# A change to a kernel

A Trainium2 kernel in raw Bass for eight cores. Each change is traced through the code before it is run; then its result is given, and at the end why.

## The inputs

From the reference program:

~~~python
D_MODEL = 1024
BATCH = 8
SEQ = 2048
DEPTH = 2
DEC_BATCH = 128
DEC_SEQ = 8
PAST_LEN = 16384
PAGE_SIZE = 128
GLA_HEADS = 4
GLA_KEY_DIM = D_MODEL // 2
GLA_VAL_DIM = D_MODEL
GLA_HEAD_K = GLA_KEY_DIM // GLA_HEADS
GLA_HEAD_V = GLA_VAL_DIM // GLA_HEADS
GLA_GATE_RANK = 16
GLA_GATE_NORMALIZER = 16.0
GLA_CHUNK = 64
POOL_WIDTH = D_MODEL // 2
POOL_WINDOWS = (2, 4, 8, 16)
POOL_GROUPS = 4
POOL_GROUP_DIM = POOL_WIDTH // POOL_GROUPS
POOL_HIST = 15
SG_WIDTH = D_MODEL // 2
SG_GROUPS = 4
SG_GROUP_DIM = SG_WIDTH // SG_GROUPS
SG_CHUNK = 128
N_BRANCHES = 3
D_FF = 4 * D_MODEL
EPS = 1e-6
SPLIT_SIZES = (GLA_KEY_DIM, GLA_KEY_DIM, GLA_VAL_DIM, GLA_VAL_DIM, GLA_GATE_RANK,
               POOL_WIDTH, SG_WIDTH, SG_WIDTH, N_BRANCHES * D_MODEL)
IN_COLS = 2 * GLA_KEY_DIM + 2 * GLA_VAL_DIM + GLA_GATE_RANK + POOL_WIDTH + 2 * SG_WIDTH + N_BRANCHES * D_MODEL
kernel_name = "hybrid_gla_pool_sgmlp_decode_step"
def setup_inputs(seed: int = 0) -> dict:
    key = jax.random.key(seed)
    ks = jax.random.split(key, 24)
    f32 = jnp.float32
    def nrm(k, shape, scale):
        return jax.random.normal(k, shape, f32) * scale
    return {
        "x_prompt": nrm(ks[0], (BATCH, SEQ, D_MODEL), 1.0),
        "x_sample": nrm(ks[1], (DEC_BATCH, DEC_SEQ, D_MODEL), 1.0),
        "state_gla": nrm(ks[2], (DEPTH, DEC_BATCH, GLA_HEADS, GLA_HEAD_K, GLA_HEAD_V), 1.0),
        "state_pool": nrm(ks[3], (DEPTH, DEC_BATCH, POOL_HIST, POOL_WIDTH), 1.0),
        "norm_mix": 1.0 + nrm(ks[4], (DEPTH, D_MODEL), 0.02),
        "w_in": nrm(ks[5], (DEPTH, D_MODEL, IN_COLS), D_MODEL ** -0.5),
        "w_gk2": nrm(ks[6], (DEPTH, GLA_GATE_RANK, GLA_KEY_DIM), GLA_GATE_RANK ** -0.5),
        "b_gk": nrm(ks[7], (DEPTH, GLA_KEY_DIM), 0.01),
        "gla_norm": 1.0 + nrm(ks[8], (DEPTH, GLA_HEAD_V), 0.02),
        "w_pool_mix": nrm(ks[9], (DEPTH, POOL_GROUPS, POOL_GROUP_DIM, POOL_GROUP_DIM), POOL_GROUP_DIM ** -0.5),
        "pool_scale": 1.0 + nrm(ks[10], (DEPTH, POOL_WIDTH), 0.02),
        "w_spatial": nrm(ks[11], (DEPTH, SG_GROUPS, SG_CHUNK, SG_CHUNK), SG_CHUNK ** -0.5),
        "b_spatial": 1.0 + nrm(ks[12], (DEPTH, SG_GROUPS, SG_CHUNK), 0.02),
        "w_br_a": nrm(ks[13], (DEPTH, GLA_VAL_DIM, D_MODEL), GLA_VAL_DIM ** -0.5),
        "w_br_b": nrm(ks[14], (DEPTH, POOL_WIDTH, D_MODEL), POOL_WIDTH ** -0.5),
        "w_br_c": nrm(ks[15], (DEPTH, SG_WIDTH, D_MODEL), SG_WIDTH ** -0.5),
        "w_out": nrm(ks[16], (DEPTH, D_MODEL, D_MODEL), D_MODEL ** -0.5),
        "norm_ffn": 1.0 + nrm(ks[17], (DEPTH, D_MODEL), 0.02),
        "w_ff1": nrm(ks[18], (DEPTH, D_MODEL, D_FF), D_MODEL ** -0.5),
        "w_ff2": nrm(ks[19], (DEPTH, D_FF, D_MODEL), D_FF ** -0.5),
        "norm_final": 1.0 + nrm(ks[20], (D_MODEL,), 0.02),
    }
~~~

## The kernel

This version passes the check below. Parts that the changes do not touch are left out, as marked.

~~~python
import numpy as np
import concourse.bass as bass
import concourse.mybir as mybir
from concourse.bass_utils import run_bass_kernel_spmd
F32 = mybir.dt.float32
BF16 = mybir.dt.bfloat16
AF = mybir.ActivationFunctionType
ALU = mybir.AluOpType
NCORES = 8
D = 1024
KT = 8
SEQ = 2048
DEPTH = 2
NSEQ_S = 16
LS = 8
# ... lines 16 to 18 left out
NSLOT = 7
WINDOWS = (2, 4, 8, 16)
NTILE = 17
NB = 4
T = 512
S = "S"
QSCALE = 128.0 ** -0.5
V_GLAN, V_BGK, V_PSC = 0, 4, 12
# ... lines 27 to 40 left out
def gla_main(l, b):
# ... lines 42 to 46 left out
    g = [("go", l, b, m) for m in range(8)]
    if b == 0:
        return [("vS", l, 0), v[0], v[1], ("glrS", l), ("glr", l, b), v[2], ("gateS", l), gate[0], v[3], ("gatexS", l), gx[0], gate[1], ("vS", l, 1), v[4], gx[1],
                v[5], v[6], v[7], ("kS", l), k[0], ("qS", l), q[0], gate[2], k[1], gx[2], q[1], gate[3], k[2], gx[3], q[2], k[3], q[3],
                ("goS", l, 0), g[0], g[1], g[2], ("sp1", l), g[3], ("goS", l, 1), g[4], ("sp2", l), g[5], ("prep", l), g[6], ("sp3", l, 0), g[7]]
# ... lines 52 to 68 stand in the diff
        if hp:
            out.append([("sp3", l, 1)])
# ... lines 71 to 98 stand in the diff
    out, n, left = [], 0, list(extra)
    for st in main:
        out.append(st)
        if st[0] in HEAVY:
            if n >= start and (n - start) % every == 0 and left:
                out += left.pop(0)
            n += 1
    for piece in left:
        out += piece
    return out
def timetable():
# ... lines 110 to 119 stand in the diff
        if l == 0:
# ... lines 121 to 137 stand in the diff
                if b == S:
                    for pi in range(3):
                        out += [("gtS", l, hf, pi), ("brS", l, hf, pi)]
                    continue
                for pi in range(3):
                    for m4 in range(4):
                        out += [("gt", l, hf, b, pi, m4), ("br", l, hf, b, pi, m4)]
                        if n == 0 and pi == 0:
# ... lines 146 to 156 stand in the diff
            if n < len(ffn):
                s, b = ffn[n]
                if b == S:
                    out += [("upS", l, s, 0), ("upS", l, s, 1)]
                else:
                    for m in range(KT):
                        out.append(("up", l, s, b, m))
                        if back and m in (2, 5):
                            out.append(back.pop(0))
            if n > 0:
                s, b = ffn[n - 1]
                for t in tiles(b):
                    out += [("dn", l, s, t, 0), ("dn", l, s, t, 1)]
# ... lines 170 to 181 stand in the diff
        self.eng = eng
        self.past = {}
    def wait_ge(self, sem, value):
        if value > self.past.get(id(sem), 0):
            self.eng.wait_ge(sem, value)
            self.past[id(sem)] = value
def build(counted):
    nc = bass.Bass("TRN2", target_bir_lowering=False)
    TT = timetable()
    def din(name, shape, dt=F32):
        return nc.dram_tensor(name, list(shape), dt, kind="ExternalInput").ap()
    def dout(name, shape):
        return nc.dram_tensor(name, list(shape), F32, kind="ExternalOutput").ap()
    def dtmp(name, shape, dt):
        return nc.dram_tensor(name, list(shape), dt, kind="Internal").ap()
# ... lines 197 to 213 left out
    vecs = din("vecs", [128, 20])
# ... lines 215 to 243 left out
    def sig(name, *key, by=1):
        total[name] = total.get(name, 0) + by
        value[(name,) + key] = total[name]
        return sem_of(name), by
    def at(name, *key):
        return sem_of(name), (0 if counted is None else counted["value"][(name,) + key])
# ... lines 250 to 253 left out
    def full(key):
        k, n = where(key)
        return sem_of("full%d" % k), n + 1
    def free(key):
        k, n = where(key)
        bank_frees[k] += 1
        return sem_of("free%d" % k), 1
    def freed(key):
        k, n = where(key)
        return sem_of("free%d" % k), n + 1
    def sbc(name, shape, dt=F32):
        return nc.alloc_sbuf_tensor(name, list(shape), dt)
    ps = nc.alloc_psum_tensor("ps", [128, 8, 512], F32)
    def bank(key):
        return ps[:, where(key)[0], :]
    vec_t = sbc("vec_t", [128, 20])
# ... lines 270 to 289 left out
    ssq = [sbc("ssq%d" % i, [128, 1]) for i in range(8)]
    wn = sbc("wn", [128, D])
# ... lines 292 to 294 left out
    W = RW + NSLOT * 8 * KB
    END = nc.sbuf_usable_end // 32 * 32
    assert W + 101 * KB <= END, (W + 101 * KB, END)
    def sba(name, shape, dt, kb):
        return nc.alloc_sbuf_tensor_at(name, list(shape), dt, offset=W + int(kb * KB))
    hnS = nc.alloc_sbuf_tensor_at("hnS", [128, KT, 128], BF16, offset=X0)
# ... lines 301 to 306 stand in the diff
        if t == 0:
            return hnS[:, :, :]
# ... lines 309 to 314 left out
    go = [sba("go%d" % p, [128, KT, T], BF16, (53, 16)[p]) for p in range(2)]
# ... lines 316 to 320 left out
    Sb = [sba("Sb%d" % h, [128, 256], BF16, 65 + 0.5 * h) for h in range(4)]
    sqg = [sba("sqg%d" % i, [128, 2, 128], BF16, 67 + i) for i in range(2)]
    tmp4 = [sba("tmp4_%d" % i, [128, 4, 128], F32, 69 + 2 * i) for i in range(2)]
    rsg = [sba("rsg%d" % i, [128, 256], F32, 73 + i) for i in range(2)]
# ... lines 325 to 334 left out
    goS = sba("goS", [128, KT, 128], BF16, 94)
# ... lines 336 to 338 left out
    sqgS = sba("sqgS", [128, 2, 128], BF16, 67.5)
    rsgS = sba("rsgS", [128, 256], F32, 85)
# ... lines 341 to 343 left out
    OBC = [sba("OBC%d" % i, [128, KT, T], BF16, (37, 0)[i]) for i in range(2)]
    vtk = sba("vtk", [128, 4, 512], BF16, 45)
    hst = sba("hst", [128, 2, 512], F32, 49)
    xfS = sba("xfS", [128, 4, NSEQ_S, 23], F32, 53)
# ... lines 348 to 351 left out
    OBS = sba("OBS", [128, KT, 128], BF16, 98)
# ... lines 353 to 355 left out
    sg = [sba("sg%d" % i, [128, T], F32, 85 + 2 * i) for i in range(2)]
# ... lines 357 to 361 left out
    hx = [sba("hx%d" % i, [128, D], BF16, (58, 24)[i]) for i in range(2)]
# ... lines 363 to 398 left out
    def pe_program():
# ... lines 400 to 420 left out
        def normed(stage, l, b):
# ... lines 422 to 435 left out
        def token_major(key, banks, w, rows_, kts=KT):
# ... lines 437 to 443 left out
        for st in TT:
# ... lines 445 to 456 left out
            elif kind == "T":
# ... lines 458 to 461 left out
                rows_ = {"i": xn, "o": hx, "f": fx}[stage][t % 2]
# ... lines 463 to 568 left out
            elif kind == "sp3":
                _, l, hp = st
# ... lines 571 to 580 left out
            elif kind == "smp":
                _, l, u = st
                hp, i = u // NSEQ_S, u % NSEQ_S
# ... lines 584 to 599 left out
            elif kind == "sN":
                _, l, hp = st
# ... lines 602 to 732 left out
    def act_program():
        act = Seq(nc.scalar)
# ... lines 735 to 740 stand in the diff
                act.wait_ge(*at("one7", 0))
                A(out=ssq[7][:, :], in_=ssq[7][:, :], func=AF.Ln).then_inc(*sig("tab", 0))
                for i in range(2):
                    act.wait_ge(*full(("wn0", 1)))
                    act.wait_ge(*full(("wn0", i)))
                    A(out=wn[:, i * 512:(i + 1) * 512], in_=bank(("wn0", i)), func=AF.Copy).then_inc(*free(("wn0", i)))
            elif kind == "norm":
                _, stage, l, t = st
                s = ssq[t % 8]
                if stage == "i":
                    act.wait_ge(*at("x%d" % (t % NX), t))
                    src, junk = xt[t % NX], xj
                    if t == 7:
                        act.wait_ge(*at("tab", 0))
                elif stage == "o":
                    for hf in range(2):
                        act.wait_ge(*freed(("out", l, t, hf)))
                    src, junk = hB[t], hx[t % 2]
# ... lines 759 to 853 left out
            elif kind == "go":
# ... lines 855 to 860 left out
                A(out=go[b % 2][:, m, :], in_=bank(st), func=AF.Silu).then_inc(*free(st))
            elif kind == "goS":
# ... lines 863 to 866 left out
                act.wait_ge(*full(st))
# ... lines 868 to 880 stand in the diff
                    continue
                act.wait_ge(*freed(("kv", l, t, h2)))
                act.wait_ge(*full(("o", l, t, h2)))
                for i in range(2):
# ... lines 885 to 887 left out
                    A(out=Sb[h][:, :], in_=U[h][:, :], func=AF.Copy, scale=eblP[h][:, t + 1:t + 2]).then_inc(*sig("Sb", l, t, h))
            elif kind in ("N", "sN"):
# ... lines 890 to 902 stand in the diff
                A(out=r[:, :], in_=r[:, :], func=AF.Exp, scale=-0.5).then_inc(*sig("rsg", l, t, h2))
            elif kind == "smp":
# ... lines 905 to 916 stand in the diff
                    act.wait_ge(*at("U", l, 15, h))
                    A(out=U[h][:, :], in_=U[h][:, :], func=AF.Copy, scale=eblP[h][:, 16:17]).then_inc(*sig("ufin", l, h))
# ... lines 919 to 930 stand in the diff
                _, l, b, g = st
                if b == 0:
                    for h in range(4):
                        act.wait_ge(*freed(("q", l, NB - 1, h)))
                        act.wait_ge(*freed(("k", l, NB - 1, h)))
                        act.wait_ge(*at("ebl", l, NB - 1, h))
                else:
                    act.wait_ge(*at("pool", l, b - 1, 3, "end"))
# ... lines 939 to 1013 left out
            elif kind == "fin":
                t = st[1]
                s = ssq[t % 8]
                if t < NTILE - 1:
                    for hf in range(2):
                        act.wait_ge(*freed(("dn", 1, 3, t, hf)))
                    if t >= 8:
                        act.wait_ge(*at("final", t - 8))
                    else:
                        act.wait_ge(*at("normed", "o", 1, NTILE - 1))
                    if t == 0:
                        act.wait_ge(*full(("T", "o", 1, NTILE - 1)))
                    A(out=fj[:, :], in_=hB[t][:, :], func=AF.Square, accum_out=s[:, 0:1]).then_inc(*sig("sumsq", "y", t))
                    act.wait_ge(*at("sumsq", "y", t))
                    A(out=s[:, 0:1], in_=s[:, 0:1], func=AF.Ln, bias=EPS, scale=1.0 / D).then_inc(*sig("lnms", "y", t))
                    act.wait_ge(*at("lnms", "y", t))
# ... lines 1030 to 1036 stand in the diff
                    A(out=fj[:, 512:1024], in_=hB[t][:, 512:1024], func=AF.Square, accum_out=s1[:, 0:1]).then_inc(*sig("sumsq", "y1", t))
                    act.wait_ge(*at("sumsq", "y1", t))
                    act.wait_ge(*at("half", t))
                    A(out=s1[:, 0:1], in_=s1[:, 0:1], func=AF.Ln, bias=s0[:, 0:1], scale=1.0 / D).then_inc(*sig("lnms", "y", t))
                    act.wait_ge(*at("lnms", "y", t))
                    A(out=s1[:, 0:1], in_=s1[:, 0:1], func=AF.Exp, scale=-0.5).then_inc(*sig("rstd", "y", t))
    def dve_program():
        dve = Seq(nc.vector)
        V = nc.vector
# ... lines 1046 to 1050 left out
        def pool_adds(ev, l, key, src, g, nseq, L, dst):
            cur, lo = src, 0
            before = None
            if sums:
                dve.wait_ge(*at(*sums[-1]))
            sums.append((ev, l) + key + ("end",))
            for k, d in enumerate((1, 2, 4, 8)[:g + 1]):
                nx = pt[k % 2][:, 0:nseq * (15 + L)].rearrange("p (i t) -> p i t", i=nseq)
                n_ = 15 + L - lo - d
                if before is not None:
                    dve.wait_ge(*at(ev, l, *key, before))
                V.tensor_tensor(out=nx[:, :, lo + d:15 + L], in0=cur[:, :, lo + d:15 + L], in1=cur[:, :, lo:lo + n_], op=ALU.add).then_inc(*sig(ev, l, *key, k))
                before = k
                cur = nx
# ... lines 1065 to 1070 stand in the diff
        V.tensor_copy(out=ident_bf[:, :], in_=ident[:, :]).then_inc(*sig("identbf", 0))
        V.memset(wglr[:, :, :], 0.0).then_inc(*sig("zero", 0))
# ... lines 1073 to 1078 left out
        dve.wait_ge(*at("rst", 0))
        V.memset(rst[:, 0, 0:512:LS], 0.0).then_inc(*sig("rst", 1))
# ... lines 1081 to 1087 stand in the diff
                    for i in range(2):
                        dve.wait_ge(*freed(("wn0", i)))
                    if t == 2:
                        dve.wait_ge(*at("vecs", 0))
                        V.tensor_scalar(out=nbg[:, :], in0=vec_t[:, V_BGK:V_BGK + 8], scalar1=-1.0, scalar2=None, op0=ALU.mult).then_inc(*sig("nbg", 0))
                elif stage == "o":
                    src, dst = hB[t], hx[t % 2]
                    dve.wait_ge(*at("wn", 2 * l + 1))
                else:
                    src, dst = hB[t], fx[t % 2]
                    dve.wait_ge(*at("wn", 2 * l + 2))
# ... lines 1099 to 1103 left out
                V.scalar_tensor_tensor(out=dst[:, :], in0=src[:, :], scalar=ssq[t % 8][:, 0:1], in1=wn[:, :], op0=ALU.mult, op1=ALU.mult).then_inc(*sig("normed", stage, l, t))
# ... lines 1105 to 1157 left out
            elif kind == "A":
# ... lines 1159 to 1168 left out
                V.tensor_tensor(out=attT[t % 2][:, :, :], in0=bank(("att", l, t)).rearrange("p (h t) -> p h t", h=4),
# ... lines 1170 to 1175 stand in the diff
                    h = 2 * h2 + i
                    if t:
                        dve.wait_ge(*at("Sb", l, t - 1, h))
# ... lines 1179 to 1183 left out
                    z = V.scalar_tensor_tensor(out=U[h][:, :], in0=U[h][:, :], scalar=eblP[h][:, t:t + 1], in1=bank(key)[:, i * 256:(i + 1) * 256],
                                               op0=ALU.mult, op1=ALU.add)
                    if i == 0:
                        z.then_inc(*sig("U", l, t, h))
# ... lines 1188 to 1210 stand in the diff
                dve.wait_ge(*freed(("kS", l)))
                for h in range(4):
                    V.tensor_tensor(out=kd[:, h, :].rearrange("p (i t) -> p i t", t=LS), in0=kqS[:, 1, h, :].rearrange("p (i t) -> p i t", t=LS),
                                    in1=eblS[:, h, :].unsqueeze(2).broadcast_to([128, NSEQ_S, LS]), op=ALU.mult).then_inc(*sig("kd", l, h))
# ... lines 1215 to 1222 left out
            elif kind == "sp3":
                _, l, hp = st
# ... lines 1225 to 1228 left out
            elif kind == "smp":
                _, l, u = st
                hp, i = u // NSEQ_S, u % NSEQ_S
                if u + 1 < 2 * NSEQ_S:
# ... lines 1233 to 1235 left out
                    hp_ = n // NSEQ_S
                    V.tensor_scalar(out=km[n % 2][:, :], in0=ktokS[:, hp_ * 256:(hp_ + 1) * 256], scalar1=mcol[:, n % NSEQ_S:n % NSEQ_S + 1],
                                    scalar2=None, op0=ALU.mult).then_inc(*sig("km", l, n))
                key = ("kvS", l, u)
                dve.wait_ge(*full(key))
                for q in range(2):
                    z = V.scalar_tensor_tensor(out=Sf[u % NSF][:, q, :], in0=Sf[u % NSF][:, q, :], scalar=eblS[:, 2 * hp + q, i:i + 1],
# ... lines 1243 to 1251 stand in the diff
                dve.wait_ge(*at("vecs", 0))
                for g in range(4):
                    V.tensor_scalar(out=wpm[:, g, :], in0=wpm[:, g, :], scalar1=vec_t[:, V_PSC + l * 4 + g:V_PSC + l * 4 + g + 1], scalar2=None,
                                    op0=ALU.mult).then_inc(*sig("wpmS", l, g))
                dve.wait_ge(*at("cm", 0))
                dve.wait_ge(*at("wsT", l))
                V.tensor_tensor(out=wsT[:, :, :], in0=wsT[:, :, :], in1=cm[:, 0, :].unsqueeze(1).broadcast_to([128, 4, 128]), op=ALU.mult).then_inc(*sig("wsTm", l))
                dve.wait_ge(*at("rep", l))
                for g in range(4):
                    V.tensor_tensor(out=wsS[:, g, :].rearrange("p (i t) -> p i t", t=LS), in0=cm[:, 1, :].rearrange("p (i t) -> p i t", t=LS),
# ... lines 1262 to 1281 left out
            elif kind == "pl":
# ... lines 1283 to 1289 left out
                src = xf[:, g, :].unsqueeze(1)
                dst = OBC[b % 2][:, g, :].unsqueeze(1)
                cur, z = pool_adds("pool", l, (b, g), src, g, 1, T, dst)
                z.then_inc(*sig("pool", l, b, g, "end"))
                if b == 0:
                    dve.wait_ge(*at("invc", 0))
                    V.tensor_tensor(out=fix[:, :], in0=cur[:, 0, 15:31], in1=invc[:, g, :], op=ALU.mult).then_inc(*sig("fix", l, g))
# ... lines 1297 to 1310 stand in the diff
                dve.wait_ge(*freed(("uS", l)))
                V.tensor_tensor(out=OBS[:, 4:8, :], in0=bank(st).rearrange("p (g t) -> p g t", g=4), in1=OBS[:, 4:8, :], op=ALU.mult).then_inc(*free(st))
            elif kind == "sg":
# ... lines 1314 to 1318 left out
                V.tensor_tensor(out=uv, in0=bank(st).rearrange("p (g t) -> p g t", g=4), in1=uv, op=ALU.mult).then_inc(*free(st))
# ... lines 1320 to 1366 left out
            elif kind in ("up", "upS"):
# ... lines 1368 to 1379 left out
                else:
# ... lines 1381 to 1386 left out
                    rv = r[:, :].rearrange("p (m t) -> p m t", m=4)
                    V.tensor_tensor(out=aS[:, 4 * i:4 * i + 4, :], in0=rv, in1=rv, op=ALU.mult).then_inc(*sig("aS", l, s, i))
            elif kind == "dn":
# ... lines 1390 to 1393 left out
                if s == 0:
                    dve.wait_ge(*at("normed", "o", l, t))
                dve.wait_ge(*full(st))
                V.tensor_tensor(out=o, in0=o, in1=bank(st), op=ALU.add).then_inc(*free(st))
# ... lines 1398 to 1404 stand in the diff
                if t < NTILE - 1:
                    V.scalar_tensor_tensor(out=hB[t][:, :], in0=hB[t][:, :], scalar=ssq[t % 8][:, 0:1], in1=wn[:, :], op0=ALU.mult, op1=ALU.mult).then_inc(*sig("final", t))
                else:
                    for i in range(2):
                        c = slice(512 * i, 512 * i + 512)
                        V.scalar_tensor_tensor(out=hB[t][:, c], in0=hB[t][:, c], scalar=ssq[1][:, 0:1], in1=wn[:, c], op0=ALU.mult, op1=ALU.mult).then_inc(*sig("finalh", i))
# ... lines 1411 to 1416 stand in the diff
            pos = 0
            for src, kts in chunk_parts(l, nm):
                dst = ring[:, k, pos:pos + kts * 512].rearrange("p (k w) -> p k w", w=512)
                pos += kts * 512
                G.dma_start(out=dst, in_=src).then_inc(*sig("w%d" % k, c, by=16))
        after = {}
        for c, st in last_step.items():
            if c + NSLOT < DEPTH * NCH:
                after.setdefault(st, []).append(c)
        load(0)
        pool.wait_ge(*at("zero", 0))
        G.dma_start(out=wglr[:, :, 0:16], in_=w_glr[0]).then_inc(*sig("wglr", 0, by=16))
        G.dma_start(out=wgk2[:, :], in_=w_gk2[0]).then_inc(*sig("wgk2", 0, by=16))
        for c in range(1, NSLOT):
            load(c)
        for st in TT:
            kind = st[0]
            if kind == "layer":
                l = st[1]
                for h in range(4):
# ... lines 1437 to 1439 left out
                    G.memset(U[h][:, :], 0.0).then_inc(*sig("U0", l, h))
                if l:
                    pool.wait_ge(*full(("glr", l - 1, NB - 1)))
                    G.dma_start(out=wglr[:, :, 0:16], in_=w_glr[l]).then_inc(*sig("wglr", l, by=16))
# ... lines 1444 to 1449 left out
            elif kind == "gatexS":
                l = st[1]
                G.dma_start(out=wpm[:, :, :], in_=w_pmT[l].rearrange("g d c -> d g c")).then_inc(*sig("wpm", l, by=16))
                G.dma_start(out=bsp[0:1, :, :], in_=b_sp[l:l + 1]).then_inc(*sig("bsp", l, by=16))
                G.dma_start(out=bsS[0:1, :, :, :], in_=b_sp[l][:, 0:8].rearrange("(o g) t -> o g t", o=1).unsqueeze(2).broadcast_to([1, 4, NSEQ_S, LS])).then_inc(
                    *sig("bsS", l, by=16))
                G.dma_start(out=wsT[:, :, :], in_=w_spT[l].rearrange("g s t -> s g t")).then_inc(*sig("wsT", l, by=16))
            elif kind == "P":
# ... lines 1458 to 1473 stand in the diff
                    for t_ in (2, 3):
                        pool.wait_ge(*at("hst%d" % t_, 0))
                pool.wait_ge(*at("Sfld0", l, 0))
                G.tensor_copy(out=Sinb[0][:, :, :], in_=Sf[0][:, :, :]).then_inc(*sig("Sinb", l, 0))
            elif kind == "smp":
                _, l, u = st
                n = u + 1
                if n < 2 * NSEQ_S:
# ... lines 1482 to 1488 left out
    def sp_program():
        sp = Seq(nc.sync)
# ... lines 1491 to 1495 left out
        def sf_load(l, u):
            hp, i = u // NSEQ_S, u % NSEQ_S
# ... lines 1498 to 1531 left out
        for st in TT:
# ... lines 1533 to 1554 left out
            elif kind == "smp":
                _, l, u = st
                hp, i = u // NSEQ_S, u % NSEQ_S
# ... lines 1558 to 1577 left out
            elif kind == "phT":
                l = st[1]
                sp.wait_ge(*freed(st))
                dma(out=pool_p[l], in_=xptok[0:15, :]).then_inc(*sig("ppst", l, by=16))
            elif kind == "obst":
                _, l, b = st
                sp.wait_ge(*at("pool", l, b, 3, "end"))
                for j in range(4):
                    sp.wait_ge(*freed(("sg", l, b, j)))
                dma(out=OB_d[b][:, :, :], in_=OBC[b % 2][:, :, :]).then_inc(*sig("OBst%d" % (b % 2), l, b, by=16))
            elif kind == "ufin":
                l = st[1]
# ... lines 1590 to 1595 stand in the diff
                if b == S:
                    branch_load(l, hf, 1)
# ... lines 1598 to 1601 left out
                elif b == 3:
                    if hf == 0:
                        branch_load(l, 1, 0)
                    else:
                        for t in (0, 1):
                            h_load(l, t)
                        sp.wait_ge(*full(("brS", l, 1, 2)))
                        for t in (2, 3):
                            h_load(l, t)
                        sp.wait_ge(*full(("br", l, 1, 2, 2, 3)))
                        for t in (4, 5, 6, 7):
# ... lines 1613 to 1618 stand in the diff
                sp.wait_ge(*full(("br", l, 1, 3, 2, 3)))
                for t in (8, 9, 10, 11):
                    h_load(l, t)
                sp.wait_ge(*at("mg", l, 1, 3, 3))
                for t in (12, 13, 14, 15):
                    h_load(l, t)
            elif kind == "out" and st[2] == 5 and st[3] == 0:
                l = st[1]
                sp.wait_ge(*full(("out", l, 4, 1)))
                h_load(l, 16)
            elif kind == "up" and st[2:] == (0, 0, 7):
                l = st[1]
                sp.wait_ge(*at("normed", "o", l, NTILE - 1))
                dma(out=wn[:, :], in_=nrows[2 * l + 2:2 * l + 3, :].broadcast_to([128, D])).then_inc(*sig("wn", 2 * l + 2, by=16))
            elif kind == "norm" and st[1] == "f":
                _, _, l, t = st
# ... lines 1635 to 1641 stand in the diff
                    dma(out=rows(y_p, y_s, t), in_=hB[t][:, :]).then_inc(*sig("yst", t, by=16))
                else:
                    dst = rows(y_p, y_s, t)
                    for i in range(2):
                        sp.wait_ge(*at("finalh", i))
                        dma(out=dst[:, i * 512:(i + 1) * 512], in_=hB[t][:, i * 512:(i + 1) * 512]).then_inc(*sig("yst", t, i, by=16))
        for name in ("yst", "gpst", "pscopy", "psst", "sgvst", "ppst") + tuple("gst%d" % i for i in range(NSF)):
            sp.wait_ge(sem_of(name), total[name])
# ... lines 1650 to 1657 left out
    _, counted = build(None)
# ... lines 1659 to 1674 left out
def kernel(x_prompt, x_sample, state_gla, state_pool, norm_mix, w_in, w_gk2, b_gk, gla_norm,
# ... lines 1676 to 1681 left out
    vecs = np.zeros((128, 20), np.float32)
# ... lines 1683 to 1702 left out
    xpr, xsm, sg, spl = f(x_prompt), f(x_sample), f(state_gla), f(state_pool)
# ... lines 1704 to 1722 left out
~~~

## The check

Each version is built for the chip and then run in the instruction-level simulator with its race detector on. The run must end, and the outputs must be finite and agree with the reference within bounds. A version can fail by a data race, a semaphore race, a deadlock, NaN or inf, wrong values, a read of memory that it has not written, or a refusal by the build. The simulator fills memory that was never written with NaN and refuses most reads of bytes that still belong to an earlier tile.

## Change 1, to the kernel above

~~~diff
--- before.py
+++ after.py
@@ -52,17 +52,25 @@
     return [("glr", l, b), v[0], gate[0], v[1], gx[0], gate[1], v[2], gx[1]] + v[3:8] + \
            [k[0], q[0], gate[2], k[1], gx[2], q[1], gate[3], k[2], gx[3], q[2], k[3], q[3]] + g
 def scan_pieces(l, b):
+    wide = b + 1 < NB
     out = []
     post = []
     for j in range(4):
         t = 4 * b + j
         out.append([("A", l, t)] + post)
+        if wide:
+            out.append([])
         out.append([("B", l, t, 0)])
         out.append([("Sb", l, t, 0), ("B", l, t, 1)])
-        out.append([("Sb", l, t, 1), ("N", l, t, 0), ("N", l, t, 1)])
-        post = [("P", l, t, 0), ("P", l, t, 1)]
-    out.append(post + [("h4st", l, b)])
-    return out
+        if wide:
+            out.append([("Sb", l, t, 1)])
+            out.append([("N", l, t, 0), ("P", l, t, 0)])
+        else:
+            out.append([("Sb", l, t, 1), ("N", l, t, 0), ("P", l, t, 0)])
+        post = [("N", l, t, 1), ("P", l, t, 1)]
+    if wide:
+        return out[:-1] + [out[-1] + post + [("h4st", l, b)]]
+    return out + [post, [("h4st", l, b), ("ufin", l)]]
 def sample_pieces(l):
     out = []
     for hp in range(2):
@@ -71,28 +79,28 @@
         for i in range(NSEQ_S):
             out.append([("smp", l, hp * NSEQ_S + i)])
         out.append([])
-        out.append([("sN", l, hp)])
-        out.append([("sP", l, hp)])
+        out.append([("sN", l, hp), ("sP", l, hp)])
     return out
 HEAVY = ("v", "k", "q", "go", "xp", "u", "vv")
 def mix_main(l):
-    out = [("hT", l, g) for g in range(4)]
+    out = []
     late = []
     for b in range(NB):
         out.append(("xpre", l, b))
-        if b == 0:
+        out += [("xp", l, b, 0), ("xp", l, b, 1)] + late + [("xp", l, b, 2), ("xp", l, b, 3), ("xpost", l, b)]
+        if b == 1:
             out += [("xpS", l)]
-        out += [("xp", l, b, 0), ("xp", l, b, 1)] + late + [("xp", l, b, 2), ("xp", l, b, 3), ("xpost", l, b)]
-        if b == 0:
-            out += [("uS", l), ("xptT", l)]
         for g in range(4):
             out += [("u", l, b, g), ("pl", l, b, g)]
-        if b == 0:
-            out += [("vvS", l)]
-        out += [("vv", l, b, 0)]
-        if b == 0:
-            out += [("plS", l), ("sgS", l)]
-        out += [("vv", l, b, 1), ("sg", l, b, 0), ("vv", l, b, 2), ("sg", l, b, 1), ("vv", l, b, 3), ("sg", l, b, 2)]
+            if b == 1 and g == 1:
+                out += [("xptT", l)]
+            if b == 2:
+                out += [("plS", l, g)]
+        if b == 1:
+            out += [("hT", l, g) for g in range(4)] + [("uS", l), ("vvS", l)]
+        if b == 2:
+            out += [("sgS", l)]
+        out += [("vv", l, b, 0), ("vv", l, b, 1), ("sg", l, b, 0), ("vv", l, b, 2), ("sg", l, b, 1), ("vv", l, b, 3), ("sg", l, b, 2)]
         late = [("sg", l, b, 3), ("obst", l, b)]
     return out + [("phT", l)], late
 def weave(main, extra, start=0, every=1):
@@ -110,10 +118,7 @@
     out = [("wn0",)]
     pend = None
     for t in range(5):
-        out.append(("norm", "i", 0, t))
-        if t:
-            out.append(("T", "i", 0, t - 1))
-    out.append(("T", "i", 0, 4))
+        out += [("norm", "i", 0, t), ("hx", "i", 0, t), ("T", "i", 0, t)]
     for l in range(DEPTH):
         out.append(("layer", l))
         first = gla_main(l, 0)
@@ -121,17 +126,20 @@
             ins = []
             for t in range(5, NTILE):
                 ins.append([("norm", "i", 0, t)] + ([("T", "i", 0, t - 1)] if t > 5 else []))
-                ins.append([])
-            ins[-1] = [("T", "i", 0, NTILE - 1)]
+                ins.append([("hx", "i", 0, t)])
+            ins.append([("T", "i", 0, NTILE - 1)])
             first = weave(first, ins)
+        else:
+            at_ = [i for i, st in enumerate(first) if st[0] == "v"]
+            first[at_[2]:at_[2]] = [("T", "f", 0, NTILE - 1)]
+            first[at_[0]:at_[0]] = [("T", "f", 0, NTILE - 2)]
         out += first
         rest = []
         for b in range(1, NB):
             rest.append(weave(gla_main(l, b), scan_pieces(l, b - 1)))
-        out += weave([st for part in rest for st in part], sample_pieces(l), 0, 2)
+        out += weave([st for part in rest for st in part], sample_pieces(l), 2, 2)
         mix, late = mix_main(l)
         out += weave(mix, scan_pieces(l, NB - 1))
-        out.append(("ufin", l))
         for hf in range(2):
             for n, b in enumerate((0, S, 1, 2, 3)):
                 out.append(("ld", l, hf, b))
@@ -146,11 +154,13 @@
                             if hf == 0 and m4 == 0:
                                 out += late
                             out.append(("pm", l, hf, m4))
-        order = list(range(NTILE))
-        for i, t in enumerate(order):
+        for t in range(NTILE):
             out += [("out", l, t, 0), ("out", l, t, 1), ("norm", "o", l, t)]
-            if i >= 2:
-                out.append(("T", "o", l, order[i - 2]))
+            if t >= 1:
+                out.append(("hx", "o", l, t - 1))
+            if t >= 2:
+                out.append(("T", "o", l, t - 2))
+        out.append(("hx", "o", l, NTILE - 1))
         back = [("T", "o", l, NTILE - 2), ("T", "o", l, NTILE - 1)]
         ffn = [(s, b) for s in range(4) for b in (S, 0, 1, 2, 3)]
         for n in range(len(ffn) + 1):
@@ -170,12 +180,18 @@
                     if s == 3:
                         if l + 1 < DEPTH:
                             out.append(("norm", "f", l, t))
-                            if t:
-                                out.append(("T", "f", l, t - 1))
+                            if t >= 1:
+                                out.append(("hx", "f", l, t - 1))
+                            if t >= 2:
+                                out.append(("T", "f", l, t - 2))
                         else:
                             out.append(("fin", t))
+                            if t >= 1:
+                                out.append(("finx", t - 1))
         if l + 1 < DEPTH:
-            out.append(("T", "f", l, NTILE - 1))
+            out.append(("hx", "f", l, NTILE - 1))
+        else:
+            out.append(("finx", NTILE - 1))
     return out
 class Seq:
     def __init__(self, eng):
@@ -301,6 +317,7 @@
     hnP = [nc.alloc_sbuf_tensor_at("hnP%d" % b, [128, KT, T], BF16, offset=X0 + (2 + 8 * b) * KB) for b in range(NB)]
     ring = nc.alloc_sbuf_tensor_at("wring", [128, NSLOT, 4096], BF16, offset=RW)
     tmp4S = wn[:, 0:512].rearrange("p (m t) -> p m t", m=4)
+    sq4 = wn[:, 512:1024].rearrange("p (m t) -> p m t", m=4)
     def hn(b):
         return hnS if b == S else hnP[b]
     def hn_tile(t):
@@ -735,6 +752,14 @@
         A = nc.scalar.activation
         branches = []
         ups = []
+        squared = []
+        def squares(key, l, t, h2):
+            if squared and squared[-1][0] == l:
+                act.wait_ge(*at("sqg", *squared[-1]))
+            else:
+                act.wait_ge(*(at("normed", "f", l - 1, NTILE - 1) if l else at("normed", "i", 0, NTILE - 1)))
+            squared.append((l, t, h2))
+            A(out=sq4, in_=bank(key).rearrange("p (m t) -> p m t", m=4), func=AF.Square).then_inc(*sig("osq", l, t, h2))
         for st in TT:
             kind = st[0]
             if kind == "wn0":
@@ -868,13 +893,11 @@
                 A(out=goS[:, 4 * i:4 * i + 4, :], in_=bank(st).rearrange("p (m t) -> p m t", m=4), func=AF.Silu).then_inc(*free(st))
             elif kind == "B":
                 _, l, t, h2 = st
-                if t:
-                    act.wait_ge(*at("H4m", l, t - 1, h2))
-                elif l:
+                if t == 0 and l:
                     for t_ in (4, 5, 6, 7):
                         act.wait_ge(*at("hst%d" % t_, 0))
                 act.wait_ge(*full(("o", l, t, h2)))
-                A(out=tmp4[h2][:, :, :], in_=bank(("o", l, t, h2)).rearrange("p (m t) -> p m t", m=4), func=AF.Square).then_inc(*sig("osq", l, t, h2))
+                squares(("o", l, t, h2), l, t, h2)
             elif kind == "Sb":
                 _, l, t, h2 = st
                 if t == 15:
@@ -890,13 +913,13 @@
                 if kind == "N":
                     _, l, t, h2 = st
                     if t:
-                        act.wait_ge(*freed(("o", l, t - 1, h2)))
+                        act.wait_ge(*at("H4m", l, t - 1, h2))
                     r = rsg[h2]
                 else:
                     _, l, h2 = st
                     t, r = "S", rsgS
                     if h2:
-                        act.wait_ge(*freed(("oS", l, 0)))
+                        act.wait_ge(*at("goSm", l, 0))
                 act.wait_ge(*full(st))
                 A(out=r[:, :], in_=bank(st)[:, 0:256], func=AF.Ln, bias=EPS, scale=1.0 / 256).then_inc(*free(st))
                 act.wait_ge(*freed(st))
@@ -905,12 +928,8 @@
                 _, l, u = st
                 if u % NSEQ_S == NSEQ_S - 1:
                     hp = u // NSEQ_S
-                    if hp:
-                        act.wait_ge(*at("goSm", l, 0))
-                    else:
-                        act.wait_ge(*(at("normed", "f", l - 1, NTILE - 1) if l else at("normed", "i", 0, NTILE - 1)))
                     act.wait_ge(*full(("oS", l, hp)))
-                    A(out=tmp4S, in_=bank(("oS", l, hp)).rearrange("p (m t) -> p m t", m=4), func=AF.Square).then_inc(*sig("osq", l, "S", hp))
+                    squares(("oS", l, hp), l, "S", hp)
             elif kind == "ufin":
                 l = st[1]
                 for h in range(4):
@@ -919,12 +938,11 @@
             elif kind == "hT":
                 _, l, g = st
                 act.wait_ge(*full(st))
-                if g == 0:
-                    act.wait_ge(*at("H4st0", l, 2))
                 A(out=xfS[:, g, :, 0:15], in_=bank(st)[:, 0:240].rearrange("p (i r) -> p i r", r=15), func=AF.Copy).then_inc(*free(st))
             elif kind == "xpS":
                 l = st[1]
                 act.wait_ge(*full(st))
+                act.wait_ge(*at("H4st0", l, 2))
                 A(out=xfS[:, :, :, 15:23], in_=bank(st).rearrange("p (g i t) -> p g i t", g=4, t=LS), func=AF.Copy).then_inc(*sig("xfS", l))
                 A(out=xptok[:, :], in_=bank(st), func=AF.Copy).then_inc(*free(st))
             elif kind == "xp":
@@ -1030,7 +1048,7 @@
                     A(out=s[:, 0:1], in_=s[:, 0:1], func=AF.Exp, scale=-0.5).then_inc(*sig("rstd", "y", t))
                 else:
                     s0, s1 = ssq[0], ssq[1]
-                    act.wait_ge(*at("final", t - 1))
+                    act.wait_ge(*at("final", t - 7))
                     act.wait_ge(*freed(("dn", 1, 3, t, 0)))
                     A(out=fj[:, 0:512], in_=hB[t][:, 0:512], func=AF.Square, accum_out=s0[:, 0:1]).then_inc(*sig("sumsq", "y0", t))
                     act.wait_ge(*freed(("dn", 1, 3, t, 1)))
@@ -1065,6 +1083,20 @@
                 lo += d
             dve.wait_ge(*at(ev, l, *key, before))
             return cur, V.scalar_tensor_tensor(out=dst, in0=cur[:, :, 15:15 + L], scalar=1.0 / WINDOWS[g], in1=src[:, :, 15:15 + L], op0=ALU.mult, op1=ALU.subtract)
+        def gated(key, l, t, h2, g, dst, total_):
+            ov = bank(key).rearrange("p (h a t) -> p h a t", h=2, a=2)
+            gv = g.rearrange("p (h a) t -> p h a t", a=2)
+            dv = dst.rearrange("p (h a) t -> p h a t", a=2)
+            dve.wait_ge(*at("vecs", 0))
+            dve.wait_ge(*full(key))
+            for a in range(2):
+                if a:
+                    dve.wait_ge(*at("osq", l, t, h2))
+                z = V.scalar_tensor_tensor(out=dv[:, :, a, :], in0=ov[:, :, a, :], scalar=vec_t[:, V_GLAN + l * 2 + a:V_GLAN + l * 2 + a + 1],
+                                           in1=gv[:, :, a, :], op0=ALU.mult, op1=ALU.mult)
+            z.then_inc(*free(key))
+            sq = sq4.rearrange("p (h a) t -> p h a t", a=2)
+            V.tensor_tensor(out=total_[:, :, :], in0=sq[:, :, 0, :], in1=sq[:, :, 1, :], op=ALU.add).then_inc(*sig("sqg", l, t, h2))
         V.memset(one_row[:, :], 1.0).then_inc(*sig("ones", 1))
         V.memset(ssq[7][:, :], 1.0).then_inc(*sig("one7", 0))
         dve.wait_ge(*at("ident", 0))
@@ -1081,7 +1113,7 @@
         V.memset(rst[:, 1, 0:512:128], 0.0).then_inc(*sig("rst", 2))
         for st in TT:
             kind = st[0]
-            if kind == "norm":
+            if kind == "hx":
                 _, stage, l, t = st
                 if stage == "i":
                     src, dst = xt[t % NX], xn[t % 2]
@@ -1170,6 +1202,7 @@
                                 in1=cm[:, 0, :].unsqueeze(1).broadcast_to([128, 4, 128]), op=ALU.mult).then_inc(*free(("att", l, t)))
             elif kind == "B":
                 _, l, t, h2 = st
+                b = t // 4
                 key = ("kv", l, t, h2)
                 dve.wait_ge(*full(key))
                 for i in range(2):
@@ -1188,23 +1221,14 @@
                     else:
                         z.then_inc(*free(key))
                         value[("U", l, t, h)] = total["U"]
-                sq = tmp4[h2][:, :, :].rearrange("p (h a) t -> p h a t", a=2)
-                dve.wait_ge(*at("osq", l, t, h2))
-                V.tensor_tensor(out=sqg[h2][:, :, :], in0=sq[:, :, 0, :], in1=sq[:, :, 1, :], op=ALU.add).then_inc(*sig("sqg", l, t, h2))
-            elif kind in ("P", "sP"):
-                if kind == "P":
-                    _, l, t, h2 = st
-                    key, r, t4 = ("o", l, t, h2), rsg[h2], tmp4[h2][:, :, :]
-                else:
-                    _, l, h2 = st
-                    t, key, r, t4 = "S", ("oS", l, h2), rsgS, tmp4S
-                ov = bank(key).rearrange("p (h a t) -> p h a t", h=2, a=2)
-                t4 = t4.rearrange("p (h a) t -> p h a t", a=2)
-                dve.wait_ge(*at("rsg", l, t, h2))
-                for a in range(2):
-                    z = V.scalar_tensor_tensor(out=t4[:, :, a, :], in0=ov[:, :, a, :], scalar=vec_t[:, V_GLAN + l * 2 + a:V_GLAN + l * 2 + a + 1],
-                                               in1=r[:, :].rearrange("p (h t) -> p h t", h=2), op0=ALU.mult, op1=ALU.mult)
-                z.then_inc(*free(key))
+                for m in range(4 * h2, 4 * h2 + 4):
+                    dve.wait_ge(*freed(("go", l, b, m)))
+                if t:
+                    dve.wait_ge(*at("H4m", l, t - 1, h2))
+                    dve.wait_ge(*full(("N", l, t - 1, h2)))
+                elif l:
+                    dve.wait_ge(*at("hst6", 0))
+                gated(("o", l, t, h2), l, t, h2, go[b % 2][:, 4 * h2:4 * h2 + 4, t % 4 * 128:(t % 4 + 1) * 128], tmp4[h2][:, :, :], sqg[h2])
             elif kind == "sp1":
                 l = st[1]
                 dve.wait_ge(*at("eblS", l))
@@ -1243,9 +1267,13 @@
                                                in1=bank(key)[:, q * 256:(q + 1) * 256], op0=ALU.mult, op1=ALU.add)
                 z.then_inc(*free(key))
                 if i == NSEQ_S - 1:
-                    sq = tmp4S.rearrange("p (h a) t -> p h a t", a=2)
-                    dve.wait_ge(*at("osq", l, "S", hp))
-                    V.tensor_tensor(out=sqgS[:, :, :], in0=sq[:, :, 0, :], in1=sq[:, :, 1, :], op=ALU.add).then_inc(*sig("sqg", l, "S", hp))
+                    dve.wait_ge(*freed(("goS", l, hp)))
+                    if hp:
+                        dve.wait_ge(*at("goSm", l, 0))
+                        dve.wait_ge(*full(("sN", l, 0)))
+                    else:
+                        dve.wait_ge(*(at("normed", "f", l - 1, NTILE - 1) if l else at("normed", "i", 0, NTILE - 1)))
+                    gated(("oS", l, hp), l, "S", hp, goS[:, 4 * hp:4 * hp + 4, :], tmp4S, sqgS)
             elif kind == "prep":
                 l = st[1]
                 dve.wait_ge(*at("wpm", l))
@@ -1297,14 +1325,13 @@
                     dve.wait_ge(*at("fix", l, g))
                     V.tensor_tensor(out=OBC[0][:, g, 0:16], in0=fix[:, :], in1=xf[:, g, 15:31], op=ALU.subtract).then_inc(*sig("pool", l, b, g, "end"))
             elif kind == "plS":
-                l = st[1]
+                _, l, g = st
                 dve.wait_ge(*at("xfS", l))
                 dve.wait_ge(*full(("kvS", l, 31)))
-                for g in range(4):
-                    dve.wait_ge(*freed(("hT", l, g)))
-                    dst = OBS[:, g, :].rearrange("p (i t) -> p i t", t=LS)
-                    _, z = pool_adds("plS", l, (g,), xfS[:, g, :, :], g, NSEQ_S, LS, dst)
-                    z.then_inc(*sig("plS", l, g, "end"))
+                dve.wait_ge(*freed(("hT", l, g)))
+                dst = OBS[:, g, :].rearrange("p (i t) -> p i t", t=LS)
+                _, z = pool_adds("plS", l, (g,), xfS[:, g, :, :], g, NSEQ_S, LS, dst)
+                z.then_inc(*sig("plS", l, g, "end"))
             elif kind == "sgS":
                 l = st[1]
                 dve.wait_ge(*full(st))
@@ -1398,7 +1425,7 @@
                 if l + 1 == DEPTH and s == 3 and t == NTILE - 1 and hf == 0:
                     dve.wait_ge(*at("sumsq", "y0", t))
                     V.tensor_scalar(out=ssq[0][:, 0:1], in0=ssq[0][:, 0:1], scalar1=1.0 / D, scalar2=EPS, op0=ALU.mult, op1=ALU.add).then_inc(*sig("half", t))
-            elif kind == "fin":
+            elif kind == "finx":
                 t = st[1]
                 dve.wait_ge(*at("wn", 4))
                 dve.wait_ge(*at("rstd", "y", t))
@@ -1411,6 +1438,9 @@
     def pool_program():
         pool = Seq(nc.gpsimd)
         G = nc.gpsimd
+        def headnorm(out, rows_, r):
+            rv = r[:, :].rearrange("p (h t) -> p h t", h=2).unsqueeze(2).broadcast_to([128, 2, 2, 128])
+            return G.tensor_tensor(out=out.rearrange("p (h a) t -> p h a t", a=2), in0=rows_.rearrange("p (h a) t -> p h a t", a=2), in1=rv, op=ALU.mult)
         def load(c):
             l, nm = c // NCH, CHUNKS[c % NCH]
             k = c % NSLOT
@@ -1458,16 +1488,15 @@
                 _, l, t, h2 = st
                 b, j = t // 4, t % 4
                 gv = go[b % 2][:, 4 * h2:4 * h2 + 4, j * 128:(j + 1) * 128]
-                for m in range(4 * h2, 4 * h2 + 4):
-                    pool.wait_ge(*freed(("go", l, b, m)))
                 pool.wait_ge(*freed(("o", l, t, h2)))
-                G.tensor_tensor(out=gv, in0=tmp4[h2][:, :, :], in1=gv, op=ALU.mult).then_inc(*sig("H4m", l, t, h2))
+                pool.wait_ge(*at("rsg", l, t, h2))
+                headnorm(gv, tmp4[h2][:, :, :], rsg[h2]).then_inc(*sig("H4m", l, t, h2))
             elif kind == "sP":
                 _, l, hp = st
                 gv = goS[:, 4 * hp:4 * hp + 4, :]
-                pool.wait_ge(*freed(("goS", l, hp)))
                 pool.wait_ge(*freed(("oS", l, hp)))
-                G.tensor_tensor(out=gv, in0=tmp4S, in1=gv, op=ALU.mult).then_inc(*sig("goSm", l, hp))
+                pool.wait_ge(*at("rsg", l, "S", hp))
+                headnorm(gv, tmp4S, rsgS).then_inc(*sig("goSm", l, hp))
             elif kind == "sp3" and st[2] == 0:
                 l = st[1]
                 if l:
@@ -1590,6 +1619,8 @@
                 for h in range(4):
                     sp.wait_ge(*at("ufin", l, h))
                     dma(out=gla_p[l, h], in_=U[h][:, :]).then_inc(*sig("gpst", l, h, by=16))
+                for h2 in range(2):
+                    sp.wait_ge(*at("H4m", l, 15, h2))
                 branch_load(l, 0, 0)
             elif kind == "ld":
                 _, l, hf, b = st
@@ -1613,6 +1644,7 @@
                             h_load(l, t)
                 elif b == 0 and hf == 0:
                     sp.wait_ge(*at("goSm", l, 1))
+                    sp.wait_ge(*at("sqg", l, 15, 1))
                     dma(out=wn[:, :], in_=nrows[2 * l + 1:2 * l + 2, :].broadcast_to([128, D])).then_inc(*sig("wn", 2 * l + 1, by=16))
             elif kind == "out" and st[2] == 0 and st[3] == 0:
                 l = st[1]
@@ -1635,7 +1667,7 @@
                 for hf in range(2):
                     sp.wait_ge(*freed(("dn", l, 3, t, hf)))
                 dma(out=h_d[t][:, :], in_=hB[t][:, :]).then_inc(*sig("hst%d" % t, l, by=16))
-            elif kind == "fin":
+            elif kind == "finx":
                 t = st[1]
                 if t < NTILE - 1:
                     sp.wait_ge(*at("final", t))
~~~

### Trace

1. The diff, hunk by hunk.
 - `scan_pieces`: N and P are paired; the wide form has 24 pieces; `ufin` joins the last group.
 - `sample_pieces`: sN and sP become one piece.
 - `mix_main`: xpS, hT, uS, vvS and xptT move to b=1; plS (now per g) and sgS move to b=2.
 - `timetable`: norm is split into norm (ACT) and hx (DVE), fin into fin and finx; the last two "f" transposes move into layer 1.
 - `sq4`: a new view of wn[:, 512:1024].
 - ACT: `squares` writes sq4; N and sN wait on H4m and goSm; xpS takes the H4st0 wait; fin 16 waits `final, t - 7`.
 - DVE: `gated` writes o·scale·gate into tmp4 and frees the o bank; P and sP leave DVE.
 - Pool: `headnorm` multiplies tmp4 by rsg into go.
 - SP: ufin also waits H4m 15, the wn load also waits sqg, and the final store moves to finx.

2. Scan order. For b=0..2, each j gives A+post, empty, B0, Sb0+B1, Sb1, N0+P0: 6 × 4 = 24 pieces against 24 heavy steps of `gla_main` (8 v, 4 k, 4 q, 8 go). Does DVE's wait in B(t,0) on `H4m(l, t - 1, 0)` form a cycle? P(t-1,0) needs rsg from ACT N(t-1,0), which needs the PE norm, which needs `sqg`; all these precede B(t,0) in TT. For h2=1, the post pair stands with A(t), ahead of B(t,1). No cycle.

3. Is sq4 safely shared? It is one buffer for every square. `squares` waits `sqg` of the previous square, and the reader of sq4 is the add that signals `sqg`. The first trip of layer 0 waits `normed i 0 16`; that of layer 1 waits `normed f 0 16`, the last reads of wn. The reload of wn waits `goSm(l,1)` and the new `sqg(l,15,1)`, which cover tmp4S and sq4. Closed.

4. tmp4 and sqg. For t>0 DVE waits `H4m(t-1,h2)`, Pool's read of tmp4, and `full(("N",...t-1...))`, the PE read of sqg. At l=1, t=0 it waits only `hst6` before writing tmp4 at 69 to 73 KiB; the hB placement is left out, so tile 6 covering that range cannot be confirmed. sqg is written after osq, behind ACT's `hst4`..`hst7` waits. sqgS at 67.5 lies between sqg0 (67 to 67.5) and sqg1 (68 to 68.5), each 512 bytes.

5. The Pool operands: out go is bf16 in SBUF, in0 tmp4 is fp32, and in1 is rsg viewed [128,2,2,128] with step 0 over a. That is three free dimensions, and none is PSUM, which GpSimd cannot touch. Values: (o·w·go)·rsg equals the old (o·w·rsg)·go. rsg is rewritten by N after `H4m(l,t-1,h2)` and rsgS after `goSm(l,0)`. Legal and ordered.

6. ufin. ACT waits only `at("U", l, 15, h)`, whose value for odd h counts the even head's increment. Is the odd write finished? ACT N(15,1), earlier on ACT's queue, waits its bank's fill, which PE starts after `sqg(15,1)`, which DVE issues after the U writes and completes in FIFO order. That closes U. The piece count is 4·4+2 = 18, so ufin follows heavy step index 17, u(l,1,1). obst(l,0) follows xp(l,1,1), index 13, so SP issues it first. The buffers of `branch_load` are left out.

7. Mix moves. ACT xpS now waits `H4st0(l,2)` before writing xfS, and hT follows it on ACT, so the wait removed from hT is still met. plS g waits xfS and its hT. The buffer that vvS fills until sgS in the next b is left out.

8. Norm split. In stage o, TT gives norm t, hx t-1, T t-2; hx 16 comes before the FFN, T15 and T16 inside it. In layer 1, T15 lands before the first v and T16 before the third; inserting at `at_[2]` first keeps the indices right. Those tiles serve b=3 only. Fin 16 overwrites ssq[0] and ssq[1], last read for tiles 8 and 9; `final, t - 7` is tile 9. Waiting on tile 15 would have closed a cycle with `half`; 9 does not.

9. The o bank in `gated`. ACT issues `A(out=sq4, in_=bank(key)...Square)` after `act.wait_ge(*full(("o", l, t, h2)))`. DVE issues `dve.wait_ge(*full(key))`, then the a=0 scalar_tensor_tensor with `in0=ov[:, :, a, :]`, the same bank. The only wait on ACT's read is `if a: dve.wait_ge(*at("osq", l, t, h2))`, met after a=0 is issued. Does anything order a=0 against the Square?

10. First trip, l=0, t=0, h2=0: DVE's preceding waits include kv full, go freed and vecs; none names osq. ACT waits normed and the same full. Later trips: DVE's H4m(t-1) and N(t-1) lie before the Square of t, and ACT's wait on the previous sqg lies before DVE's a=0 of t. Nothing orders the pair in either direction. The samples repeat it with oS. All 128 partitions are read, so every quadrant is shared.

11. Is read against read harmless? The data cannot change, but the Trainium skill's PSUM page says that ScalarE-read with VectorE-read on one bank and quadrant raises PSUM_COLLISION, and that colliding readers mostly get wrong data. The old P read o only after rsg, hence after the Square. The a=1 read is ordered, and so is the free.

12. Ranking. Slot order, buffer reuse and values close where printed; hB and branch buffers stay unseen. The remaining fault is the unordered ACT and DVE read of the o bank, present in every scan step. Whether the detector counts two reads as a conflict is the main doubt. The forecast is a PSUM bank conflict at the first B.

Verdict before the run: it fails with a data race (chance of passing: 44 in 100).

### Result

The version failed with a data race.

~~~text
PsumBankConflict: PSUM bank conflict (core 0): DVE READ(ps) and the earlier Activation READ(ps) both use PSUM bank 5, partitions 0-31, and nothing orders them: the earlier instruction is Activation instruction #110 and engine DVE is only synchronized with Activation instructions through #108.
Prior Instruction I-16198 : ACT Activation out=[dt.float32@wn_set+512:[[1024, 128], [1, 512]]] in=[dt.float32@ps_set+2560:[[4096, 128], [1, 512]], 0, 1, 0] func=ActivationFunctionType.Square  update:S[osq]++1
Current Instruction I-19948 : DVE TensorScalarPtr out=[dt.float32@tmp4_0_79_set:[[512, 128], [256, 2], [1, 128]]] in=[dt.float32@ps_set+2560:[[4096, 128], [256, 2], [1, 128]], dt.float32@vec_t_set:[[20, 128], [1, 1]], dt.bfloat16@go0_60_set:[[4096, 128], [1024, 2], [1, 128]]] op0=AluOpType.mult reverse0=False op1=AluOpType.mult reverse1=False apply_transpose=False is_tensor_scalar_addr=False is_scalar_tensor_tensor=True is_tensor_tensor_scan=False negate_second_output=False 
~~~

## Trying a fix

Steps 9 to 11 found this fault. The Activation `Square` into `wn[:, 512:1024]` is instruction #110, and DVE is ordered only through #108 when the a=0 multiply of `gated` reads bank 5. The `osq` wait must precede both reads, in the helper that scan and samples share.

~~~diff
--- before.py
+++ after.py
@@ -1090,7 +1090,6 @@
             dve.wait_ge(*at("vecs", 0))
             dve.wait_ge(*full(key))
+            dve.wait_ge(*at("osq", l, t, h2))
             for a in range(2):
-                if a:
-                    dve.wait_ge(*at("osq", l, t, h2))
                 z = V.scalar_tensor_tensor(out=dv[:, :, a, :], in0=ov[:, :, a, :], scalar=vec_t[:, V_GLAN + l * 2 + a:V_GLAN + l * 2 + a + 1],
                                            in1=gv[:, :, a, :], op0=ALU.mult, op1=ALU.mult)
~~~

Both DVE reads of an `o` or `oS` bank now follow the Square that signals `osq`. No cycle is added: the a=0 multiply raises no semaphore, and a=1 already needed the same wait. At l=1, t=0 the first write of `tmp4` also falls behind ACT's `hst` waits. What stays open is what the early stop hid: the moved sample steps, the left-out buffers of `vvS`, and the split norms. A pass is somewhat more likely than not. Chance of passing: 64 in 100.

The patched version passed the check.

The pass confirms that both products in `gated` now follow the Square; the patched version was not run on a chip. This cures the fault and gives up only the overlap of the a=0 product with the Square. The shared helper mends `oS` as well, so no second place needs an edit. The passing run includes the moved sample steps, the `vvS` placement and the split norms, which the forecast left open.

## Why change 1 failed

Two engines may not touch one PSUM bank and quadrant unordered, reads included: the rule comes from the message and the Trainium skill's PSUM page. Before the change, `P` read o only after `rsg`, which ACT computes from the squares.

A chip would be harmed where the two reads overlap: with overlapping streams the page measured ScalarE-read against VectorE-read raising `PSUM_COLLISION` in every execute.

The trace in hindsight. Steps 9, 10 and 11 decided it and hold. The detector does count two reads, which settles the main doubt of step 12.

Recounts agree: 24 wide pieces, 18 narrow ones, `ufin` after heavy step 17, and tiles 8 and 9 as last readers of `ssq[0]` and `ssq[1]`.

Step 4's hB placement, step 6's PE order and branch buffers, and step 7's `vvS` buffer rested on left-out lines. The failing run stopped at the conflict and said nothing of them. The patched version keeps all of them, with the wide weave of step 2, and passed; no run tested any of them alone.

To carry over. When a change lets a second engine read a PSUM bank that another engine also reads, check that a wait stands before its first access to that bank, not only a later one in the loop, since a shared wait on the bank's fill does not order the two readers against each other.
